# Block kernel: earlier start of the up-projection's first products, and rescheduled operand loads and paired last phase in the down-projection

A Trainium2 kernel in Tile, reviewed for correctness before it was run.

## The reference

~~~python
import jax, jax.numpy as jnp
from jax import lax
import numpy as np
D_MODEL = 1024
BATCH = 1
SEQ = 1024
DEPTH = 1
ATT_HEADS = 8
HEAD_DIM = 64
D_ATT = ATT_HEADS * HEAD_DIM
Q_BLOCK = 128
ATT_SCALE = HEAD_DIM ** -0.5
FORGET_BIAS_MEAN = 2.0
D_CONV = 256
CONV_WIDTH = 31
POOL_WINDOWS = (2, 4, 8, 16)
N_POOL = len(POOL_WINDOWS)
POOL_GROUP = 64
D_POOL = N_POOL * POOL_GROUP
D_MIX = D_ATT + D_CONV + D_POOL
D_IN = 3 * D_ATT + ATT_HEADS + 2 * D_CONV + D_POOL
D_FF = 2816
FFN_CONV_WIDTH = 3
EPS = 1e-6
NEG = -1e30
kernel_name = 'hybrid_fox_conformer_pool_block'
def rms_norm(x, g):
    xf = x.astype(jnp.float32)
    y = xf * lax.rsqrt(jnp.mean(xf * xf, axis=-1, keepdims=True) + EPS)
    return (y * g.astype(jnp.float32)).astype(x.dtype)
def layer_norm(x, g, b):
    xf = x.astype(jnp.float32)
    mu = jnp.mean(xf, axis=-1, keepdims=True)
    var = jnp.mean(jnp.square(xf - mu), axis=-1, keepdims=True)
    y = (xf - mu) * lax.rsqrt(var + EPS)
    return (y * g.astype(jnp.float32) + b.astype(jnp.float32)).astype(x.dtype)
def causal_depthwise_conv(x, w):
    width, channels = w.shape
    return lax.conv_general_dilated(
        x, w.astype(x.dtype)[:, None, :], window_strides=(1,),
        padding=[(width - 1, 0)], dimension_numbers=('NWC', 'WIO', 'NWC'),
        feature_group_count=channels)
def forgetting_attention(q, k, v, fg_logit):
    B, S, H, Dh = q.shape
    log_f = jax.nn.log_sigmoid(fg_logit.astype(jnp.float32))
    cum = jnp.transpose(jnp.cumsum(log_f, axis=1), (0, 2, 1))
    outs = []
    for start in range(0, S, Q_BLOCK):
        end = start + Q_BLOCK
        qb = q[:, start:end]
        kb = k[:, :end]
        vb = v[:, :end]
        s = jnp.einsum('bqhd,bkhd->bhqk', qb, kb).astype(jnp.float32) * ATT_SCALE
        s = s + cum[:, :, start:end, None] - cum[:, :, None, :end]
        qi = jnp.arange(start, end)[:, None]
        ki = jnp.arange(end)[None, :]
        s = jnp.where(ki <= qi, s, NEG)
        p = jax.nn.softmax(s, axis=-1).astype(vb.dtype)
        outs.append(jnp.einsum('bhqk,bkhd->bqhd', p, vb))
    return jnp.concatenate(outs, axis=1)
def conformer_conv(u, dw_w, dw_b, ln_g, ln_b, pw_w):
    a, b = jnp.split(u, 2, axis=-1)
    h = a * jax.nn.sigmoid(b)
    h = causal_depthwise_conv(h, dw_w) + dw_b.astype(h.dtype)
    h = layer_norm(h, ln_g, ln_b)
    h = jax.nn.silu(h)
    return h @ pw_w.astype(h.dtype)
def multiscale_pool(u, pool_w, pool_scale):
    B, S, _ = u.shape
    uf = u.astype(jnp.float32)
    cs = jnp.cumsum(uf, axis=1)
    pos = jnp.arange(1, S + 1, dtype=jnp.float32)[:, None]
    diffs = []
    for g, w in enumerate(POOL_WINDOWS):
        sl = slice(g * POOL_GROUP, (g + 1) * POOL_GROUP)
        c = cs[..., sl]
        prev = jnp.pad(c, ((0, 0), (w, 0), (0, 0)))[:, :S]
        mean = (c - prev) / jnp.minimum(pos, float(w))
        diffs.append(mean - uf[..., sl])
    d = jnp.stack(diffs, axis=2)
    y = jnp.einsum('bsgc,gcd->bsgd', d, pool_w.astype(jnp.float32))
    y = y.reshape(B, S, D_POOL) * pool_scale.astype(jnp.float32)
    return y.astype(u.dtype)
def setup_inputs(seed: int = 0) -> dict:
    key = jax.random.key(seed)
    ks = jax.random.split(key, 20)
    f32 = jnp.float32
    L = DEPTH
    def nrm(k, shape, scale):
        return jax.random.normal(k, shape, f32) * scale
    return {
        'x': nrm(ks[0], (BATCH, SEQ, D_MODEL), 1.0),
        'norm1_g': 1.0 + nrm(ks[1], (L, D_MODEL), 0.02),
        'w_in': nrm(ks[2], (L, D_MODEL, D_IN), D_MODEL ** -0.5),
        'b_f': FORGET_BIAS_MEAN + nrm(ks[3], (L, ATT_HEADS), 0.5),
        'q_norm_g': 1.0 + nrm(ks[4], (L, HEAD_DIM), 0.02),
        'k_norm_g': 1.0 + nrm(ks[5], (L, HEAD_DIM), 0.02),
        'conv_dw_w': nrm(ks[6], (L, CONV_WIDTH, D_CONV), CONV_WIDTH ** -0.5),
        'conv_dw_b': nrm(ks[7], (L, D_CONV), 0.02),
        'conv_ln_g': 1.0 + nrm(ks[8], (L, D_CONV), 0.02),
        'conv_ln_b': nrm(ks[9], (L, D_CONV), 0.02),
        'conv_pw_w': nrm(ks[10], (L, D_CONV, D_CONV), D_CONV ** -0.5),
        'pool_w': nrm(ks[11], (L, N_POOL, POOL_GROUP, POOL_GROUP), POOL_GROUP ** -0.5),
        'pool_scale': 1.0 + nrm(ks[12], (L, D_POOL), 0.1),
        'w_out': nrm(ks[13], (L, D_MIX, D_MODEL), D_MIX ** -0.5),
        'norm2_g': 1.0 + nrm(ks[14], (L, D_MODEL), 0.02),
        'w_up': nrm(ks[15], (L, D_MODEL, 2 * D_FF), D_MODEL ** -0.5),
        'ffn_dw_w': nrm(ks[16], (L, FFN_CONV_WIDTH, 2 * D_FF), FFN_CONV_WIDTH ** -0.5),
        'w_down': nrm(ks[17], (L, D_FF, D_MODEL), D_FF ** -0.5),
    }
def reference(x, norm1_g, w_in, b_f, q_norm_g, k_norm_g, conv_dw_w, conv_dw_b,
              conv_ln_g, conv_ln_b, conv_pw_w, pool_w, pool_scale, w_out,
              norm2_g, w_up, ffn_dw_w, w_down):
    B, S, _ = x.shape
    for l in range(DEPTH):
        h = rms_norm(x, norm1_g[l])
        proj = h @ w_in[l].astype(h.dtype)
        o = 0
        q = proj[..., o:o + D_ATT]; o += D_ATT
        k = proj[..., o:o + D_ATT]; o += D_ATT
        v = proj[..., o:o + D_ATT]; o += D_ATT
        fg = proj[..., o:o + ATT_HEADS]; o += ATT_HEADS
        conv_in = proj[..., o:o + 2 * D_CONV]; o += 2 * D_CONV
        pool_in = proj[..., o:o + D_POOL]
        q = rms_norm(q.reshape(B, S, ATT_HEADS, HEAD_DIM), q_norm_g[l])
        k = rms_norm(k.reshape(B, S, ATT_HEADS, HEAD_DIM), k_norm_g[l])
        v = v.reshape(B, S, ATT_HEADS, HEAD_DIM)
        fg = fg + b_f[l].astype(fg.dtype)
        att = forgetting_attention(q, k, v, fg).reshape(B, S, D_ATT)
        conv = conformer_conv(conv_in, conv_dw_w[l], conv_dw_b[l],
                              conv_ln_g[l], conv_ln_b[l], conv_pw_w[l])
        pool = multiscale_pool(pool_in, pool_w[l], pool_scale[l])
        mix = jnp.concatenate([att, conv, pool], axis=-1)
        x = x + mix @ w_out[l].astype(mix.dtype)
        h2 = rms_norm(x, norm2_g[l])
        up = h2 @ w_up[l].astype(h2.dtype)
        up = causal_depthwise_conv(up, ffn_dw_w[l])
        gate, val = jnp.split(up, 2, axis=-1)
        x = x + (jax.nn.silu(gate) * val) @ w_down[l].astype(up.dtype)
    return x
_drawn_inputs = setup_inputs
def setup_inputs(seed=0):
    import zlib
    import numpy as np
    out = dict(_drawn_inputs(seed))
    spreads = {}
    factors = {'norm1_g': 3.933,
     'q_norm_g': 8.0,
     'k_norm_g': 8.0,
     'conv_dw_b': 4.931,
     'conv_ln_g': 26.554,
     'conv_ln_b': 24.68,
     'norm2_g': 4.339}
    for name, (base, spread) in spreads.items():
        noise = np.random.default_rng([zlib.crc32(name.encode()), seed]).standard_normal(out[name].shape)
        drawn = base * np.exp(spread * noise) if base else spread * noise
        out[name] = __import__('jax').numpy.asarray(drawn.astype(out[name].dtype))
    for name, factor in factors.items():
        out[name] = (out[name] * factor).astype(out[name].dtype)
    return out
~~~

## The kernel before

This version passed the check below.

Parts that the change does not touch are left out, as marked.

~~~python
from contextlib import ExitStack
import concourse.bass as bass
import concourse.tile as tile
from concourse import mybir
from concourse.masks import make_identity
from concourse._compat import with_exitstack
F32 = mybir.dt.float32
F32R = mybir.dt.float32r
BF16 = mybir.dt.bfloat16
AF = mybir.ActivationFunctionType
ALU = mybir.AluOpType
AX = mybir.AxisListType
PSUM = bass.MemoryType.PSUM
P = 128
S = 1024
D = 1024
NT = S // P
KT = D // P
H = 8
DH = 64
D_IN = 2312
C_V, C_A, C_B, C_P = 1024, 1544, 1800, 2056
D_FF = 2816
NF = D_FF // P
CW = 31
PAD = CW - 1
EPS = 1e-6
BIG = 1e30
PC_G1, PC_CB, PC_LG, PC_LB, PC_PS = 0, 8, 10, 12, 14
PC_QG, PC_KG, PC_DW, PC_FW, PC_BF = 16, 17, 18, 80, 212
PC_N = 220
@with_exitstack
def tile_hybrid_block(ctx: ExitStack, tc: tile.TileContext, x: bass.AP, xT: bass.AP, prm: bass.AP,
# ... lines 34 to 37 left out
    right = dict(side="right")
    def split(dst_hi, dst_lo, src, lo=None):
        nc.scalar.copy(out=dst_hi, in_=src)
        (lo or nc.vector).tensor_tensor(out=dst_lo, in0=src, in1=dst_hi.bitcast(F32), op=ALU.subtract)
    def mm3(ps, a_hi, a_lo, b_hi, b_lo, first, last, more=False):
        nc.tensor.matmul(ps, a_hi, b_hi, start=first, stop=False, skip_group_check=more)
        nc.tensor.matmul(ps, a_hi, b_lo, start=False, stop=False, skip_group_check=more)
        nc.tensor.matmul(ps, a_lo, b_hi, start=False, stop=last, skip_group_check=more)
    const = ctx.enter_context(tc.tile_pool(name="const", bufs=1, **left))
    mxa = ctx.enter_context(tc.tile_pool(name="mxa", bufs=2, **left))
    s8 = ctx.enter_context(tc.tile_pool(name="s8", bufs=6, **right))
    par = const.tile([P, PC_N], F32, name="par")
# ... lines 50 to 52 left out
    ident = const.tile([P, P], F32, name="ident")
    make_identity(nc, ident)
    sel = const.tile([64, H], F32R, name="sel")
    nc.vector.tensor_tensor(out=sel, in0=ident[0:64, 0:8], in1=ident[0:64, 32:40], op=ALU.add)
    ident_b = const.tile([P, P], BF16, name="ident_b")
    nc.vector.tensor_copy(out=ident_b, in_=ident)
    mask_b = const.tile([P, P], BF16, name="mask_b")
# ... lines 60 to 62 left out
    nhalf = const.tile([P, H], F32, name="nhalf")
    nc.vector.memset(nhalf, -0.5)
    nqg = const.tile([P, 1], F32, name="nqg")
# ... lines 66 to 70 left out
    cumx = cum_ctx.enter_context(tc.tile_pool(name="cump", bufs=1, **right)).tile([64, S], F32R, name="cumx")
    rstd = const.tile([P, NT], F32, name="rstd")
    pa = ExitStack()
    hp = pa.enter_context(tc.tile_pool(name="hp", bufs=1, **left))
    wp = pa.enter_context(tc.tile_pool(name="wp", bufs=16, **left))
    tp_ = pa.enter_context(tc.tile_pool(name="tp_", bufs=3, **left))
    pa2 = ExitStack()
    rp = pa2.enter_context(tc.tile_pool(name="rp", bufs=5, **right))
    sp = pa2.enter_context(tc.tile_pool(name="sp", bufs=2, **right))
    psS_ctx = ExitStack()
    psS = psS_ctx.enter_context(tc.tile_pool(name="psS", bufs=2, space=PSUM))
    pmm = pa.enter_context(tc.tile_pool(name="pmm", bufs=4, space=PSUM))
    ptp = pa.enter_context(tc.tile_pool(name="ptp", bufs=2, space=PSUM))
    def raw(shape, name):
        t = rp.tile([P, 1056], F32, name=name, tag="raw")
        return t[0:shape[0], 0:shape[1]]
    def mmps():
        return pmm.tile([P, 512], F32, name="mm", tag="mm")
    def tpps():
        return ptp.tile([P, 512], F32, name="tp", tag="tp")
    hT = [[hp.tile([P, S], F32R, name=f"h{p}_{k}") for k in range(KT)] for p in "hl"]
# ... lines 92 to 104 left out
    def load_w(k, c0, widths, lo=None):
# ... lines 106 to 109 left out
        for w in widths:
            t = wp.tile([P, 2, 264], F32R, name="w", tag="w")
# ... lines 112 to 114 left out
    mcp = [mxa.tile([P, 4, 512], F32, name=f"mcp{g}", tag="mx") for g in range(2)]
    u = s8.tile([P, 2, 1056], F32, name="u", tag="s8")
    acc = s8.tile([P, 2, 1056], F32, name="acc", tag="s8")
    vv = [s8.tile([P, 2112], F32, name=f"v{i}", tag="s8")[:, 0:2048].rearrange("p (t c) -> p t c", t=NT)
          for i in range(2)]
    rb = s8.tile([P, 2112], F32, name="rb", tag="s8")[:, 0:S]
    put = s8.tile([P, 2, 1056], F32, name="pu", tag="s8")
    xst = [v.rearrange("p t c -> p (t c)")[:, a * D:(a + 1) * D] for v in vv for a in range(2)]
    pd = sp.tile([P, 2, 16], F32, name="pd", bufs=1)
    pw_hl = sp.tile([P, 2, 2, P], F32R, name="pw_hl", bufs=1)
    cw_hl = sp.tile([P, 2, 2, 256], F32R, name="cw_hl", bufs=1)
    fgt = sp.tile([P, NT, H], F32, name="fgt", bufs=1)
# ... lines 127 to 154 left out
    ones = sp.tile([P, P], F32, name="ones", bufs=1)
    nc.vector.memset(ones, 1.0)
    ssq = sp.tile([P, NT], F32, name="ssq", bufs=1)
# ... lines 158 to 168 left out
    def pool_work():
        pos = sp.tile([P, 16], F32, name="pos", bufs=1)
        nc.gpsimd.iota(pos, pattern=[[1, 16]], base=1, channel_multiplier=0,
                       allow_small_or_imprecise_dtypes=True)
        invw = sp.tile([P, 2], F32, name="invw", bufs=1)
# ... lines 174 to 179 left out
        for i in range(2):
# ... lines 181 to 194 left out
            m16 = sp.tile([P, 16], F32, name="m16")
# ... lines 196 to 202 left out
            for half in range(2):
                dhl = sp.tile([P, 2, 512], F32R, name="dhl", tag="shl")
# ... lines 205 to 210 left out
    def taps(c):
        for half in range(2):
            o = half * 512
            a = acc[:, c, o:o + 512]
            nc.vector.tensor_scalar(out=a, in0=u[:, c, o:o + 512], scalar1=pc(PC_DW + c * CW),
                                    scalar2=pc(PC_CB + c), op0=ALU.mult, op1=ALU.add)
            yield
            for j in range(1, CW):
                nc.vector.scalar_tensor_tensor(out=a, in0=u[:, c, o + j:o + j + 512],
                                               scalar=pc(PC_DW + c * CW + j), in1=a, op0=ALU.mult, op1=ALU.add)
                yield
    def conv_tail(half):
        o = half * 512
        yt = raw((P, S), "y").rearrange("p (t c) -> p t c", t=4)
        for t in range(4):
# ... lines 226 to 229 left out
            st = sp.tile([P, 6], F32, name="st")
            nc.vector.bn_stats(out=st, in_=ps[:, 0:256])
            mv = sp.tile([P, 2], F32, name="mv")
            nc.vector.bn_aggr(out=mv, in_=st)
            rs = sp.tile([P, 1], F32, name="rs")
            rsqrt(rs, mv[:, 1:2], 1.0, 1)
            nc.vector.tensor_scalar(out=yt[:, t, :], in0=ps[:, 0:256], scalar1=mv[:, 0:1], scalar2=rs, op0=ALU.subtract,
                                    op1=ALU.mult)
            yield
        shl = []
        for c in range(2):
# ... lines 241 to 245 left out
            s_ = sp.tile([P, 2, 512], F32R, name="s_", tag="shl")
            split(s_[:, 0], s_[:, 1], sf)
            shl.append(s_)
            yield
        for n in range(2):
            ps = tpps()
            for c in range(2):
                mm3(ps, cw_hl[:, 0, c, n * P:(n + 1) * P], cw_hl[:, 1, c, n * P:(n + 1) * P],
                    shl[c][:, 0], shl[c][:, 1], c == 0, c == 1)
            nc.vector.tensor_copy(out=mcp[half][:, n, :], in_=ps)
# ... lines 256 to 267 left out
    fps = {(f, half): mmps() if f[0] == "a" else psS.tile([P, 512], F32, name="s", tag="s")
           for f in early for half in range(2)}
    for k in range(KT):
        load_w(k, C_A, (256, 256))
        load_xT(k)
        for f in early:
            for half in range(2):
                feat_mm(fps[f, half], f, k, half)
    for t in range(NT):
        x_stats(t)
    for k in range(KT):
# ... lines 279 to 295 left out
    nc.sync.dma_start(out=cwr, in_=conv_pw.rearrange("(c p) n -> p c n", p=P))
    split(cw_hl[:, 0], cw_hl[:, 1], cwr)
    pwr = raw((P, 256), "pwr").rearrange("p (c n) -> p c n", c=2)
    nc.vector.memset(pwr, 0.0)
    for g in range(4):
        ps_ = slice((g % 2) * 64, (g % 2) * 64 + 64)
        nc.sync.dma_start(out=pwr[ps_, g // 2, (g % 2) * 64:(g % 2) * 64 + 64], in_=pool_w[g])
    split(pw_hl[:, 0], pw_hl[:, 1], pwr)
    tok_chunks = [(C_V, 256), (C_V + 256, 264), (0, 256), (512, 256), (256, 256), (768, 256)]
    qk = {}
    def tok_mm(c0, w, t):
        ps = mmps()
        ts = slice(t * P, (t + 1) * P)
        for k in range(KT):
            w_ = wt[(c0, k)]
            mm3(ps[:, 0:w], hhi[k][:, ts], hlo[k][:, ts], w_[:, 0, 0:w], w_[:, 1, 0:w], k == 0, k == KT - 1)
        return ps
    def gate_cumsum():
        fz = sp.tile([P, NT * H], F32, name="fz", bufs=1)
        z = fgt.rearrange("p t h -> p (t h)")
        nc.vector.scalar_tensor_tensor(out=fz, in0=z, scalar=-1.0, in1=z, op0=ALU.mult, op1=ALU.max)
        nc.scalar.activation(out=fz, in_=fz, func=AF.Exp, scale=-1.0)
        nc.vector.tensor_scalar(out=fz, in0=fz, scalar1=1.0, scalar2=None, op0=ALU.add)
        nc.scalar.activation(out=fz, in_=fz, func=AF.Ln)
        nc.vector.scalar_tensor_tensor(out=fz, in0=z, scalar=0.0, in1=fz, op0=ALU.min, op1=ALU.subtract)
        lf = raw((H, S), "lf")
        for half in range(2):
# ... lines 323 to 327 left out
        cum = raw((H, S), "cum")
        nc.vector.tensor_tensor_scan(out=cum, data0=lf, data1=lf, initial=0.0, op0=ALU.add, op1=ALU.min)
        nc.vector.memset(cumx.bitcast(F32), 0.0)
        nc.vector.tensor_copy(out=cumx[0:H], in_=cum)
        nc.vector.tensor_tensor(out=cumx[32:32 + H], in0=cum, in1=cumx[0:H].bitcast(F32), op=ALU.subtract)
    qkT = {}
    qkp_ctx = ExitStack()
    rows = [slice(0, 64), slice(64, 128)]
    def prep_pair(pr, bank):
        ch, off = pr // 2, (pr % 2) * P
        tl = []
        for e in range(2):
            tl.append([qkp.tile([P, S], F32R, name=n, tag=n) for n in ("qT", "kh", "kl")])
            qkT[2 * pr + e] = tl[e]
        for src in range(2):
            for half in range(2):
                ps = bank()
                sl = slice(half * 512, half * 512 + 512)
                for j in range(4):
                    nc.tensor.transpose(out=ps[:, j * P:(j + 1) * P],
                                        in_=qk[src, ch][:, half * 4 + j, off:off + P], identity=ident)
                for e in range(2):
                    r, o = rows[e], rows[1 - e]
                    qT, kh, kl = tl[e]
                    hi, lo, gain = (qT, qT, nqg[r]) if src == 0 else (kh, kl, par[r, PC_KG:PC_KG + 1])
                    ro = o if src == 0 else r
                    nc.scalar.activation(out=hi[r, sl], in_=ps[r, :], func=AF.Copy, scale=gain)
                    nc.vector.scalar_tensor_tensor(out=lo[ro, sl], in0=ps[r, :], scalar=gain,
                                                   in1=hi[r, sl].bitcast(F32), op0=ALU.mult, op1=ALU.subtract)
                    if src == 1:
                        for t in (kh, kl):
                            nc.sync.dma_start(out=t[o, sl].bitcast(F32), in_=t[r, sl].bitcast(F32))
# ... lines 360 to 362 left out
    for ci, (c0, w) in enumerate(tok_chunks):
        if ci >= 2:
            dst = s8.tile([P, 2112], F32, name="qk", tag="s8")[:, 0:2048].rearrange("p (t c) -> p t c", t=NT)
            qk[ci % 2, (ci - 2) // 2] = dst
        if ci == 4:
# ... lines 368 to 370 left out
            qkp = qkp_ctx.enter_context(tc.tile_pool(name="qkp", bufs=3, **right))
            bg = prep_pair(0, tpps)
        for t in range(NT):
            ps = tok_mm(c0, w, t)
            if ci + 2 < len(tok_chunks):
                load_w(t, tok_chunks[ci + 2][0], (256,), nc.gpsimd)
            if ci < 2:
                nc.scalar.activation(out=vv[ci][:, t, :], in_=ps[:, 0:256], func=AF.Copy, scale=rstd[:, t:t + 1])
                if ci == 1:
                    nc.vector.scalar_tensor_tensor(out=fgt[:, t, :], in0=ps[:, 256:264],
                                                   scalar=rstd[:, t:t + 1],
                                                   in1=par[:, PC_BF:PC_BF + H], op0=ALU.mult, op1=ALU.add)
                step(3)
            else:
                sq = tp_.tile([P, DH], F32, name="sq")
                ss = tp_.tile([P, 4], F32, name="ss")
# ... lines 387 to 391 left out
                nc.vector.tensor_tensor(out=dst[:, t, :].rearrange("p (h d) -> p h d", d=DH),
                                        in0=ps[:, 0:256].rearrange("p (h d) -> p h d", d=DH),
                                        in1=ss[:, :, None].broadcast_to([P, 4, DH]), op=ALU.mult)
                step(3 if ci < 4 else 1)
        if ci == 1:
            gate_cumsum()
# ... lines 398 to 400 left out
    mxb = ctx.enter_context(tc.tile_pool(name="mxb", bufs=4, **left))
    matt = [mxb.tile([P, 4, 512], F32, name=f"matt{g}", tag="mx") for g in range(2)]
    pb = ExitStack()
    bp = pb.enter_context(tc.tile_pool(name="bp", bufs=2, **left))
    psT = pb.enter_context(tc.tile_pool(name="psT", bufs=3, space=PSUM))
    psX = pb.enter_context(tc.tile_pool(name="psX", bufs=1, space=PSUM))
    psF = pb.enter_context(tc.tile_pool(name="psF", bufs=2, space=PSUM))
    def xbank():
        return psX.tile([P, 512], F32, name="px", tag="px")
    def fbank():
        return psF.tile([P, 512], F32, name="f", tag="f")
    hd = {}
    def prep_head(h):
        vhl = bp.tile([P, NT, P], F32R, name="vhl")
        src = vv[h // 4][:, :, (h % 4) * DH:(h % 4) * DH + DH]
        split(vhl[:, :, 0:DH], vhl[:, :, DH:P], src, nc.gpsimd)
        ck = bp.tile([P, S], F32, name="ck")
        for half in range(2):
            ps = fbank()
            sl = slice(half * 512, half * 512 + 512)
            nc.tensor.matmul(ps, sel[:, h:h + 1].broadcast_to([64, P]), cumx[:, sl], start=True, stop=True)
            nc.scalar.copy(out=ck[:, sl], in_=ps)
        hd[h] = (vhl, ck)
    pr_t = {}
    def scores(h, g):
        qT, kh, kl = qkT[h]
        vhl, ck = hd[h]
        for i in (2 * g, 2 * g + 1):
            n = (i + 1) * P
            pt = bp.tile([P, 256 * (g + 1)], F32, name=f"p{g}", bufs=2)
            m = bp.tile([P, 2], F32, name="m", bufs=8)
            init = 3e38
            for c0 in range(0, n, 512):
                c1 = min(n, c0 + 512)
                ps = psS.tile([P, 512], F32, name="s", tag="s")
                for b, part in enumerate((kh, kl)):
                    nc.tensor.matmul(ps[:, 0:c1 - c0], qT[:, i * P:(i + 1) * P], part[:, c0:c1], start=b == 0,
                                     stop=b == 1 and c1 < n)
                if c1 == n:
                    nc.tensor.matmul(ps[:, n - P - c0:n - c0], ident_b, mask_b, start=False, stop=True)
                mc = m[:, c0 // 512:c0 // 512 + 1]
                nc.vector.tensor_tensor_reduce(out=pt[:, c0:c1], in0=ps[:, 0:c1 - c0], in1=ck[:, c0:c1], scale=1.0,
                                               scalar=init, op0=ALU.add, op1=ALU.min, accum_out=mc)
                init = mc
            l = bp.tile([P, 2], F32, name="l", bufs=8)
# ... lines 446 to 450 left out
    def values(h, g):
# ... lines 452 to 454 left out
        for jj in range(g + 1):
            ps = psT.tile([P, 512], F32, name="t", tag="t")
            j0, j1 = 2 * jj, 2 * jj + 1
            srcs = [(p0, j0), (p1, j0), (p1, j1)] if jj == g else [(p0, j0), (p1, j0), (p0, j1), (p1, j1)]
            for a, (p, j) in enumerate(srcs):
                nc.tensor.transpose(out=ps[:, a * P:(a + 1) * P], in_=p[:, j * P:(j + 1) * P], identity=ident)
            n = len(srcs) * P
            pt = bp.tile([P, 2, 512], F32R, name="pt", bufs=4)
            split(pt[:, 0, 0:n], pt[:, 1, 0:n], ps[:, 0:n])
            c = 512 - n if jj == g else 0
            for b in range(2):
                if jj == 0 and b == 1:
                    pt0 = pt
                else:
                    nc.tensor.matmul(po[:, 0:256], vhl[:, j0, :], pt[:, b, 0:256], start=jj + b == 0, stop=False)
                nc.tensor.matmul(po[:, c:256], vhl[:, j1, :], pt[:, b, 256:n], start=False, stop=False)
        nc.tensor.matmul(po[:, 0:256], vhl[:, 0, :], pt0[:, 1, 0:256], start=False, stop=True)
        r = slice((h % 2) * 64, (h % 2) * 64 + 64)
        tmp = bp.tile([P, 256], F32, name="at")
        nc.scalar.copy(out=tmp[r, :], in_=po[64:128, 0:256])
        o = (g % 2) * 256
        nc.vector.tensor_tensor(out=matt[g // 2][r, h // 2, o:o + 256], in0=po[0:64, 0:256], in1=tmp[r, :], op=ALU.add)
    x2 = [None] * 4
    wo = {}
    def load_wo(half, k0, pool, bufs=2):
        sl = slice(half * 512, half * 512 + 512)
        for a in range(2):
            t = s8.tile([P, 2112], F32R, name="wo", tag="s8")[:, 0:2048].rearrange("p (k a n) -> p k a n", k=2, a=2)
            for b in range(2):
                k = k0 + 2 * a + b
                wr = pool.tile([P, 512], F32, name="wor", bufs=bufs)
                nc.sync.dma_start(out=wr, in_=w_out[k * P:(k + 1) * P, sl])
                split(t[:, b, 0], t[:, b, 1], wr, nc.gpsimd)
                wo[k, half] = t[:, b]
    def x2_slice(t, half):
        return x2[t // 2][:, (t % 2) * D + half * 512:(t % 2) * D + half * 512 + 512]
    def mix_mm(ps, m, half, k0):
        for n in range(4):
            w = wo[k0 + n, half]
            mm3(ps, m[:, 0, n, :], m[:, 1, n, :], w[:, 0], w[:, 1], n == 0, n == 3)
    def mix_out(g, half):
        for t in range(4 * g, 4 * g + 4):
            m = bp.tile([P, 2, 4, P], F32R, name="ms", bufs=1)
            o = (t % 4) * P
            split(m[:, 0], m[:, 1], mcp[g][:, :, o:o + P], nc.gpsimd)
            xr = bp.tile([P, 512], F32, name="wor")
            sl = slice(half * 512, half * 512 + 512)
            nc.sync.dma_start(out=xr, in_=x[t * P:(t + 1) * P, sl])
            ps = fbank()
            mix_mm(ps, m, half, 4)
            nc.vector.tensor_tensor(out=x2_slice(t, half), in0=ps, in1=xr, op=ALU.add)
            yield
    def mix_work():
        x2[0] = mxb.tile([P, 2048], F32, name="x2", tag="mx")
        x2[1] = mxb.tile([P, 2048], F32, name="x2", tag="mx")
        load_wo(0, 4, bp)
        yield from mix_out(0, 0)
        while not prep_done[0]:
            yield
        load_wo(1, 4, bp)
        yield from mix_out(0, 1)
        x2[2] = mxa.tile([P, 2048], F32, name="x2", tag="mx")
        x2[3] = s8.tile([P, 2112], F32, name="x2s", tag="s8")[:, 0:2048]
        yield from mix_out(1, 0)
        load_wo(0, 0, bp)
        yield from mix_out(1, 1)
    prep_done = [False]
    fill = mix_work()
    stages = [(h, g) for h in range(H) for g in (3, 0, 2, 1)]
    LOOK = 3
    prep_head(0)
    for st in stages[:LOOK]:
        scores(*st)
    pp = None
    for n, (h, g) in enumerate(stages):
        if n % 4 == 0 and h + 1 < H:
            prep_head(h + 1)
        if n + LOOK < len(stages):
            scores(*stages[n + LOOK])
        if n % 8 == 1 and h + 2 < H:
            pp = prep_pair(h // 2 + 1, fbank)
        if pp is not None:
            next(pp, None)
            prep_done[0] |= h == 5 and n % 8 == 7
        values(h, g)
        if n >= 4 and (n % 2 == 0 or prep_done[0]):
            next(fill, None)
    for _ in fill:
# ... lines 543 to 548 left out
    hp2 = mlp.enter_context(tc.tile_pool(name="hp2", bufs=8, **left))
    wx = mlp.enter_context(tc.tile_pool(name="wx", bufs=1, **left))
    ps_ctx = ExitStack()
    psE = ps_ctx.enter_context(tc.tile_pool(name="psE", bufs=1, space=PSUM))
    pcx = ExitStack()
    cp = pcx.enter_context(tc.tile_pool(name="cp", bufs=2, **left))
    psC = pcx.enter_context(tc.tile_pool(name="psC", bufs=2, space=PSUM))
    psD = pcx.enter_context(tc.tile_pool(name="psD", bufs=2, space=PSUM))
    x2d = tc.dram_tile([NT, P, D], F32, name="x2d")
    gd = tc.dram_tile([NF, P, S], F32, name="gd")
    def slot(pool, tag, name, dtype=F32):
        n = 2112 if tag == "s8" else 2048
        return pool.tile([P, n], dtype, name=name, tag=tag)[:, 0:2048].rearrange("p (q n) -> p q n", q=4)
    def hx(name, dtype=F32):
        return slot(hp2, "hx", name, dtype)
    hq = {q: hx(f"h{q}") for q in ("11", "21")}
    T = {q: (hx(f"t{q}h", F32R), hx(f"t{q}l", F32R)) for q in ("11", "21")}
    hq.update({q: hx(f"h{q}") for q in ("2", "3")})
    T["22"] = (slot(s8, "s8", "t22h", F32R), slot(mxa, "mx", "t22l", F32R))
    def sub(out, a, b):
        nc.vector.tensor_tensor(out=out, in0=a, in1=b, op=ALU.subtract)
    g2b = cp.tile([P, D], F32, name="g2b", bufs=1)
    nc.sync.dma_start(out=g2b, in_=g2)
    ms = {}
    def mix_att(t, half):
        g, o = t // 4, (t % 4) * P
        if half == 0:
            ms[t] = cp.tile([P, 2, 4, P], F32R, name="ms", bufs=3)
            split(ms[t][:, 0], ms[t][:, 1], matt[g][:, :, o:o + P])
        ps = psC.tile([P, 512], F32, name="c", tag="c")
        mix_mm(ps, ms[t], half, 0)
        xs = x2_slice(t, half)
        nc.vector.tensor_tensor(out=xs, in0=ps, in1=xs, op=ALU.add)
    raws, hl = {}, {}
    def load_up(f):
        raws[f] = slot(wx, "wx", "wur")
        nc.sync.dma_start(out=raws[f], in_=w_up[f].rearrange("p q k n -> p q (k n)"))
    def split_raw(f):
        hi = slot(mxb, "mx", "wuh", F32R)
        lo = slot(mxb, "mx", "wul", F32R)
        split(hi[:, 0:3], lo[:, 0:3], raws[f][:, 0:3])
        hl[f] = [(hi, lo)]
    SKEW = 2
    load_up(0)
    load_wo(1, 0, cp, 4)
    for t in range(SKEW):
        mix_att(t, 0)
    for t in range(NT):
        mix_att(t, 1)
        if t + SKEW < NT:
            mix_att(t + SKEW, 0)
        xh = cp.tile([P, D], F32, name="xh")
        xs = x2[t // 2][:, (t % 2) * D:(t % 2) * D + D]
        nc.gpsimd.dma_start(out=x2d[t], in_=xs)
        ss = cp.tile([P, 1], F32, name="ss2")
        nc.scalar.activation(out=xh, in_=xs, func=AF.Square, accum_out=ss)
        rsqrt(ss, ss, D, 1)
        nc.vector.scalar_tensor_tensor(out=xh, in0=xs, scalar=ss, in1=g2b, op0=ALU.mult, op1=ALU.mult)
        ts = slice((t % 4) * P, (t % 4) * P + P)
        pq = []
        for q in range(2):
            ps = psD.tile([P, 512], F32, name="d", tag="d")
# ... lines 611 to 614 left out
        if t < 4:
            for q, quad in enumerate(("11", "21")):
                hi, lo = T[quad]
                split(hi[:, :, ts], lo[:, :, ts], pq[q])
                nc.scalar.copy(out=hq[quad][:, :, ts], in_=pq[q])
        else:
            t1, t2, t3, t4 = [hq[q][:, :, ts] for q in ("11", "2", "3", "21")]
            nc.scalar.copy(out=t3, in_=pq[0])
            sub(t1, pq[0], t1)
            hi, lo = T["22"]
            split(hi[:, :, ts], lo[:, :, ts], pq[1])
            sub(t2, pq[1], t1)
            sub(t3, pq[1], t3)
            sub(t4, t4, t2)
        if t == 3:
            split_raw(0)
    pcx.close()
    ep = mlp.enter_context(tc.tile_pool(name="ep", bufs=4, **left))
    psO = ps_ctx.enter_context(tc.tile_pool(name="psO", bufs=1, space=PSUM))
    def ex(name, dtype=F32):
        return slot(ep, "ep", name, dtype)
    ws = {}
    def add_sums(f):
        r = raws[f]
        s = ws[f] = ex("ws")
        nc.vector.tensor_tensor(out=s[:, 0], in0=r[:, 3], in1=r[:, 2], op=ALU.add)
        sub(s[:, 1], s[:, 0], r[:, 0])
        sub(s[:, 2], r[:, 0], r[:, 3])
        sub(s[:, 3], r[:, 1], s[:, 1])
    def split_sums(f):
        hi, lo = ex("wsh", F32R), ex("wsl", F32R)
        split(hi, lo, ws[f])
        hl[f].append((hi, lo))
    def prod(ps, side, i, q, first, last):
        (hi, lo), (th, tl) = side, T[q]
        for k in range(4):
            ks = slice(k * P, k * P + P)
            mm3(ps, hi[:, i, ks], lo[:, i, ks], th[:, k], tl[:, k], first and k == 0, last and k == 3, True)
    def taps3(ac, us, e, f):
        w0 = PC_FW + (e * NF + f) * 3
        nc.scalar.activation(out=ac, in_=us, func=AF.Copy, scale=pc(w0 + 2))
        for j in (1, 2):
            nc.vector.scalar_tensor_tensor(out=ac[:, j:S], in0=us[:, 0:S - j], scalar=pc(w0 + 2 - j), in1=ac[:, j:S],
                                           op0=ALU.mult, op1=ALU.add)
    def make_T(q, src, *homes_):
        hi, lo = [slot(*home, f"t{q}{n}", F32R) for home, n in zip(homes_, "hl")]
        split(hi, lo, src)
        T[q] = (hi, lo)
    def up(f):
        pool = (psE, psO)[f % 2]
        b1, b2, b3 = [pool.tile([P, 512], F32, name=n, tag=n) for n in ("b1", "b2", "b3")]
        raw_hl = hl[f][0]
        u = ex("u").rearrange("p (e h) n -> p e (h n)", e=2)
        ug, uv = u[:, 0], u[:, 1]
        h0, h1 = slice(0, 512), slice(512, 1024)
        prod(b1, raw_hl, 0, "11", True, True)
        nc.scalar.copy(out=ug[:, h0], in_=b1)
        prod(b2, raw_hl, 1, "21", True, True)
        nc.vector.tensor_tensor(out=ug[:, h0], in0=ug[:, h0], in1=b2, op=ALU.add)
        if f == 0:
            add_sums(0)
            split_sums(0)
            make_T("2", hq["2"], (s8, "s8"), (s8, "s8"))
            make_T("1", hq["11"], (s8, "s8"), (s8, "s8"))
            make_T("3", hq["3"], (s8, "s8"), (mxa, "mx"))
            make_T("4", hq["21"], (hp2, "hx"), (hp2, "hx"))
        sums = hl[f][1]
        prod(b1, sums, 1, "2", False, True)
        nc.scalar.copy(out=ug[:, h1], in_=b1)
        prod(b3, sums, 0, "1", True, True)
        nc.scalar.copy(out=uv[:, h1], in_=b3)
        if f + 1 < NF:
            load_up(f + 1)
            split_raw(f + 1)
            add_sums(f + 1)
        prod(b1, sums, 2, "3", False, True)
        nc.vector.tensor_tensor(out=uv[:, h1], in0=uv[:, h1], in1=b1, op=ALU.add)
        prod(b3, sums, 3, "22", False, True)
        nc.vector.tensor_tensor(out=ug[:, h1], in0=ug[:, h1], in1=b3, op=ALU.add)
        if f + 1 < NF:
            split_sums(f + 1)
        a = hx("ac").rearrange("p (e h) n -> p e (h n)", e=2)
        taps3(a[:, 0], ug, 0, f)
        nc.scalar.activation(out=a[:, 0], in_=a[:, 0], func=AF.Silu)
        prod(b1, raw_hl, 2, "4", False, True)
        nc.scalar.copy(out=uv[:, h0], in_=b1)
        taps3(a[:, 1], uv, 1, f)
        nc.gpsimd.tensor_tensor(out=a[:, 1], in0=a[:, 1], in1=a[:, 0], op=ALU.mult)
# ... lines 703 to 706 left out
    NH = NF // 2
    psX = mlp.enter_context(tc.tile_pool(name="psX", bufs=1, space=PSUM, reuse_waits="tile"))
    X = [psX.tile([P, 512], F32, name=f"x{t}") for t in range(4)]
    Y = [psX.tile([P, 512], F32, name=f"y{t}") for t in range(4)]
    halves = (slice(0, 512), slice(512, 1024))
    def ga(dst, q, n):
        f = n + NH * (q[1] == "2")
        nc.sync.dma_start(out=dst, in_=gd[f][:, halves[q[0] == "2"]])
    def wb(dst, q, n):
        f = n + NH * (q[0] == "2")
        nc.sync.dma_start(out=dst, in_=w_down[f * P:(f + 1) * P, halves[q[1] == "2"]])
    def raw4(n):
        return slot(*((wx, "wx") if n % 3 == 0 else (ep, "ep")), "dr")
    def packed(per, count, names):
        got = []
        for n in range(count):
            if n % per == 0:
                pool, tag = next(names)
                cur = slot(pool, tag, "res")
            w = 4 // per
            got.append(cur[:, (n % per) * w:(n % per) * w + w])
        return got
    homes = iter([(s8, "s8")] * 6 + [(hp2, "hx")] * 8 + [(mxa, "mx")] * 2 + [(ep, "ep")] * 2)
    def load_acc(th, dh):
        t = slot(*next(homes), "acc")
        for j in range(4):
            nc.sync.dma_start(out=t[:, j], in_=x2d[th * 4 + j][:, halves[dh]])
        return t
    def add_to(acc, banks):
        for t in range(4):
            with tc.high_priority():
                nc.vector.tensor_tensor(out=acc[:, t], in0=acc[:, t], in1=banks[t], op=ALU.add)
    def store(acc, th, dh):
        for t in range(4):
            nc.gpsimd.dma_start(out=out[(th * 4 + t) * P:(th * 4 + t + 1) * P, halves[dh]], in_=acc[:, t])
    def step_mm(banks, h, i, first, last):
        hi, lo = h
        for t in range(4):
            ts = slice(t * P, t * P + P)
            mm3(banks[t], hi[:, i, ts], lo[:, i, ts], hi[:, i + 1], lo[:, i + 1], first, last, True)
    def hilo():
        return slot(mxb, "mx", "dh", F32R), slot(mxb, "mx", "dl", F32R)
    raw_t, st, ab, a11 = {}, [], [], []
    def load(p, n):
        r = raw_t[p, n] = slot(*raw_home[len(raw_t) % 3], "dr")
        if p == "a":
            ga(r[:, 0], "11", n)
            wb(r[:, 1], "11", n)
            ga(r[:, 2], "12", n)
            wb(r[:, 3], "21", n)
        elif p == "b":
            ga(r[:, 0], "22", n)
            ga(ab[n][:, 0], "21", n)
            wb(r[:, 1], "11", n)
            wb(ab[n][:, 1], "12", n)
            ga(a11[n][:, 0], "11", n)
            wb(r[:, 2], "22", n)
        elif p == "c":
            ga(r[:, 0], "12", n)
            wb(r[:, 1], "22", n)
        else:
            ga(r[:, 0], "22", n)
            wb(r[:, 1], "21", n)
    def prep(p, n):
        r = raw_t[p, n]
        if p == "b":
            nc.vector.tensor_tensor(out=r[:, 0], in0=r[:, 0], in1=ab[n][:, 0], op=ALU.add)
            sub(r[:, 1], ab[n][:, 1], r[:, 1])
            sub(st[n][:, 0], r[:, 0], a11[n][:, 0])
            sub(st[n][:, 1], r[:, 2], r[:, 1])
        elif p == "c":
            sub(r[:, 0], r[:, 0], st[n][:, 0])
            sub(ab[n][:, 0], a11[n][:, 0], ab[n][:, 0])
            sub(ab[n][:, 1], r[:, 1], ab[n][:, 1])
        elif p == "d":
            sub(r[:, 1], r[:, 1], st[n][:, 1])
        h = hilo()
        if p == "a":
            split(h[0], h[1], r)
        elif p == "d":
            split(h[0][:, 0:2], h[1][:, 0:2], r[:, 0:2])
        else:
            split(h[0][:, 0:2], h[1][:, 0:2], st[n] if p == "b" else ab[n])
            split(h[0][:, 2:4], h[1][:, 2:4], r[:, 0:2])
        return h
    raw_home = ((wx, "wx"), (ep, "ep"), (ep, "ep"))
    steps = [(p, n) for p in "abcd" for n in range(NH)]
    AHEAD, ready = 2, None
    order = ctx.enter_context(tc.manual_schedule(engines={mybir.EngineType.SP}))
    for i in range(-AHEAD, len(steps)):
        if i == 0:
            st += packed(2, NH, homes)
            ab += packed(2, NH, homes)
            a11 += packed(4, NH, homes)
        if 0 <= i + AHEAD < len(steps):
            load(*steps[i + AHEAD])
        if 0 <= i + 1 < len(steps):
            ready = prep(*steps[i + 1])
        if i < 0:
            h = ready
            continue
        p, n = steps[i]
        if (p, n) == ("a", NH - 4):
            acc11 = load_acc(0, 0)
        if (p, n) == ("b", NH - 4):
            acc12 = load_acc(0, 1)
            acc22 = load_acc(1, 1)
        if (p, n) == ("d", 0):
            homes = iter([(s8, "s8")])
            acc21 = load_acc(1, 0)
        last = n == NH - 1
        step_mm(X, h, 0, (p, n) == ("a", 0), last)
        if p != "d":
            step_mm(Y, h, 2, n == 0 and p in "ab", last)
        h = ready
        if last:
            if p == "a":
                add_to(acc11, X)
                add_to(acc11, Y)
                store(acc11, 0, 0)
            elif p == "b":
                add_to(acc12, X)
                add_to(acc22, Y)
            elif p == "c":
                add_to(acc22, X)
                store(acc22, 1, 1)
                add_to(acc12, Y)
                store(acc12, 0, 1)
            else:
                add_to(acc21, X)
                store(acc21, 1, 0)
    mlp.close()
_INS = ["x", "xT", "prm", "g2", "w_in", "conv_pw", "pool_w", "w_out", "w_up", "w_down"]
_OUTS = [((1024, 1024), "float32")]
def _layout(i):
    import numpy as np
    def cols(a):
        return np.asarray(a).reshape(-1, P).T
    x = np.asarray(i["x"])[0]
    prm = np.concatenate([
        cols(i["norm1_g"][0]), cols(i["conv_dw_b"][0]), cols(i["conv_ln_g"][0]), cols(i["conv_ln_b"][0]),
        cols(i["pool_scale"][0]),
        cols(np.tile(np.asarray(i["q_norm_g"][0]), 2)), cols(np.tile(np.asarray(i["k_norm_g"][0]), 2)),
        np.asarray(i["conv_dw_w"][0]).reshape(CW, 2, P).transpose(2, 1, 0).reshape(P, 2 * CW),
        np.asarray(i["ffn_dw_w"][0]).reshape(3, 2 * NF, P).transpose(2, 1, 0).reshape(P, 6 * NF),
        np.tile(np.asarray(i["b_f"][0])[None], (P, 1)),
    ], axis=1)
    return {
# ... lines 855 to 857 left out
        "g2": np.tile(np.asarray(i["norm2_g"][0])[None], (P, 1)),
# ... lines 859 to 866 left out
def kernel(**inputs):
# ... lines 868 to 872 left out
    laid = _layout(inputs)
    nc = _bacc.Bacc("TRN2", target_bir_lowering=False, num_devices=1)
    arrays, args = {}, []
    for name in _INS:
        a = _np.ascontiguousarray(laid[name])
        arrays[f"in_{name}_dram"] = a
        args.append(nc.dram_tensor(f"in_{name}_dram", a.shape, _mybir.dt.from_np(a.dtype), kind="ExternalInput").ap())
    for i, (shape, dtype) in enumerate(_OUTS):
        dt = _mybir.dt.from_np(_np.dtype(dtype))
        args.append(nc.dram_tensor(f"out_{i}_dram", shape, dt, kind="ExternalOutput").ap())
    with _tile.TileContext(nc, schedule_with_timeline_sim=True) as tc:
        tile_hybrid_block(tc, *args)
    r = _run(nc, [arrays], core_ids=[0])
    got = tuple(r.results[0][f"out_{i}_dram"] for i in range(len(_OUTS)))
    return got[0].reshape(1, S, D)
~~~

## The change

The change fills idle engine time at two phase boundaries. The first two products of up-block 0, its weight sums and three quarters of the splits of three transformed operands are now traced before the last token tile is normalised. In the down-projection, the resident `ab` and `a11` operands are streamed in through a queue, one or two loads per step from phase a onward, instead of arriving in a burst with phase b. Phase d handles two contraction blocks per step, and `acc21` is fetched earlier into a slot that is already free.

~~~diff
--- before.py
+++ after.py
@@ -564,10 +564,8 @@
     hq = {q: hx(f"h{q}") for q in ("11", "21")}
     T = {q: (hx(f"t{q}h", F32R), hx(f"t{q}l", F32R)) for q in ("11", "21")}
     hq.update({q: hx(f"h{q}") for q in ("2", "3")})
     T["22"] = (slot(s8, "s8", "t22h", F32R), slot(mxa, "mx", "t22l", F32R))
-    def sub(out, a, b):
-        nc.vector.tensor_tensor(out=out, in0=a, in1=b, op=ALU.subtract)
     g2b = cp.tile([P, D], F32, name="g2b", bufs=1)
     nc.sync.dma_start(out=g2b, in_=g2)
     ms = {}
     def mix_att(t, half):
@@ -587,17 +585,27 @@
         hi = slot(mxb, "mx", "wuh", F32R)
         lo = slot(mxb, "mx", "wul", F32R)
         split(hi[:, 0:3], lo[:, 0:3], raws[f][:, 0:3])
         hl[f] = [(hi, lo)]
-    SKEW = 2
-    load_up(0)
-    load_wo(1, 0, cp, 4)
-    for t in range(SKEW):
-        mix_att(t, 0)
-    for t in range(NT):
-        mix_att(t, 1)
-        if t + SKEW < NT:
-            mix_att(t + SKEW, 0)
+    def sub(out, a, b):
+        nc.vector.tensor_tensor(out=out, in0=a, in1=b, op=ALU.subtract)
+    ws = {}
+    def add_sums(f, s):
+        r = raws[f]
+        ws[f] = s
+        nc.vector.tensor_tensor(out=s[:, 0], in0=r[:, 3], in1=r[:, 2], op=ALU.add)
+        sub(s[:, 1], s[:, 0], r[:, 0])
+        sub(s[:, 2], r[:, 0], r[:, 3])
+        sub(s[:, 3], r[:, 1], s[:, 1])
+    def prod(ps, side, i, q, first, last):
+        (hi, lo), (th, tl) = side, T[q]
+        for k in range(4):
+            ks = slice(k * P, k * P + P)
+            mm3(ps, hi[:, i, ks], lo[:, i, ks], th[:, k], tl[:, k], first and k == 0, last and k == 3, True)
+    def psum(f):
+        pool = psE if f % 2 == 0 else psO
+        return [pool.tile([P, 512], F32, name=n, tag=n) for n in ("b1", "b2", "b3")]
+    def h2T(t):
         xh = cp.tile([P, D], F32, name="xh")
         xs = x2[t // 2][:, (t % 2) * D:(t % 2) * D + D]
         nc.gpsimd.dma_start(out=x2d[t], in_=xs)
         ss = cp.tile([P, 1], F32, name="ss2")
@@ -625,69 +633,74 @@
             split(hi[:, :, ts], lo[:, :, ts], pq[1])
             sub(t2, pq[1], t1)
             sub(t3, pq[1], t3)
             sub(t4, t4, t2)
+    SKEW = 2
+    load_up(0)
+    load_wo(1, 0, cp, 4)
+    for t in range(SKEW):
+        mix_att(t, 0)
+    for t in range(NT):
+        mix_att(t, 1)
+        if t + SKEW < NT:
+            mix_att(t + SKEW, 0)
+        if t == NT - 1:
+            bank0 = psum(0)
+            prod(bank0[0], hl[0][0], 0, "11", True, True)
+            prod(bank0[1], hl[0][0], 1, "21", True, True)
+            T["2"] = (slot(s8, "s8", "t2h", F32R), slot(s8, "s8", "t2l", F32R))
+            T["1"] = (slot(s8, "s8", "t1h", F32R), slot(s8, "s8", "t1l", F32R))
+            T["3"] = (slot(s8, "s8", "t3h", F32R), slot(mxa, "mx", "t3l", F32R))
+            for q, src in (("2", "2"), ("1", "11"), ("3", "3")):
+                split(T[q][0][:, :, 0:384], T[q][1][:, :, 0:384], hq[src][:, :, 0:384])
+        h2T(t)
         if t == 3:
             split_raw(0)
+            add_sums(0, slot(mxb, "mx", "ws"))
     pcx.close()
     ep = mlp.enter_context(tc.tile_pool(name="ep", bufs=4, **left))
     psO = ps_ctx.enter_context(tc.tile_pool(name="psO", bufs=1, space=PSUM))
     def ex(name, dtype=F32):
         return slot(ep, "ep", name, dtype)
-    ws = {}
-    def add_sums(f):
-        r = raws[f]
-        s = ws[f] = ex("ws")
-        nc.vector.tensor_tensor(out=s[:, 0], in0=r[:, 3], in1=r[:, 2], op=ALU.add)
-        sub(s[:, 1], s[:, 0], r[:, 0])
-        sub(s[:, 2], r[:, 0], r[:, 3])
-        sub(s[:, 3], r[:, 1], s[:, 1])
     def split_sums(f):
         hi, lo = ex("wsh", F32R), ex("wsl", F32R)
         split(hi, lo, ws[f])
         hl[f].append((hi, lo))
-    def prod(ps, side, i, q, first, last):
-        (hi, lo), (th, tl) = side, T[q]
-        for k in range(4):
-            ks = slice(k * P, k * P + P)
-            mm3(ps, hi[:, i, ks], lo[:, i, ks], th[:, k], tl[:, k], first and k == 0, last and k == 3, True)
     def taps3(ac, us, e, f):
         w0 = PC_FW + (e * NF + f) * 3
         nc.scalar.activation(out=ac, in_=us, func=AF.Copy, scale=pc(w0 + 2))
         for j in (1, 2):
             nc.vector.scalar_tensor_tensor(out=ac[:, j:S], in0=us[:, 0:S - j], scalar=pc(w0 + 2 - j), in1=ac[:, j:S],
                                            op0=ALU.mult, op1=ALU.add)
-    def make_T(q, src, *homes_):
-        hi, lo = [slot(*home, f"t{q}{n}", F32R) for home, n in zip(homes_, "hl")]
-        split(hi, lo, src)
-        T[q] = (hi, lo)
     def up(f):
-        pool = (psE, psO)[f % 2]
-        b1, b2, b3 = [pool.tile([P, 512], F32, name=n, tag=n) for n in ("b1", "b2", "b3")]
+        b1, b2, b3 = bank0 if f == 0 else psum(f)
         raw_hl = hl[f][0]
         u = ex("u").rearrange("p (e h) n -> p e (h n)", e=2)
         ug, uv = u[:, 0], u[:, 1]
         h0, h1 = slice(0, 512), slice(512, 1024)
-        prod(b1, raw_hl, 0, "11", True, True)
+        if f > 0:
+            prod(b1, raw_hl, 0, "11", True, True)
         nc.scalar.copy(out=ug[:, h0], in_=b1)
-        prod(b2, raw_hl, 1, "21", True, True)
+        if f > 0:
+            prod(b2, raw_hl, 1, "21", True, True)
         nc.vector.tensor_tensor(out=ug[:, h0], in0=ug[:, h0], in1=b2, op=ALU.add)
         if f == 0:
-            add_sums(0)
             split_sums(0)
-            make_T("2", hq["2"], (s8, "s8"), (s8, "s8"))
-            make_T("1", hq["11"], (s8, "s8"), (s8, "s8"))
-            make_T("3", hq["3"], (s8, "s8"), (mxa, "mx"))
-            make_T("4", hq["21"], (hp2, "hx"), (hp2, "hx"))
+            r = slice(384, 512)
+            split(T["2"][0][:, :, r], T["2"][1][:, :, r], hq["2"][:, :, r])
+            split(T["1"][0][:, :, r], T["1"][1][:, :, r], hq["11"][:, :, r])
+            split(T["3"][0][:, :, r], T["3"][1][:, :, r], hq["3"][:, :, r])
+            T["4"] = (hx("t4h", F32R), hx("t4l", F32R))
+            split(*T["4"], hq["21"])
         sums = hl[f][1]
         prod(b1, sums, 1, "2", False, True)
         nc.scalar.copy(out=ug[:, h1], in_=b1)
         prod(b3, sums, 0, "1", True, True)
         nc.scalar.copy(out=uv[:, h1], in_=b3)
         if f + 1 < NF:
             load_up(f + 1)
             split_raw(f + 1)
-            add_sums(f + 1)
+            add_sums(f + 1, ex("ws"))
         prod(b1, sums, 2, "3", False, True)
         nc.vector.tensor_tensor(out=uv[:, h1], in0=uv[:, h1], in1=b1, op=ALU.add)
         prod(b3, sums, 3, "22", False, True)
         nc.vector.tensor_tensor(out=ug[:, h1], in0=ug[:, h1], in1=b3, op=ALU.add)
@@ -745,9 +758,13 @@
             ts = slice(t * P, t * P + P)
             mm3(banks[t], hi[:, i, ts], lo[:, i, ts], hi[:, i + 1], lo[:, i + 1], first, last, True)
     def hilo():
         return slot(mxb, "mx", "dh", F32R), slot(mxb, "mx", "dl", F32R)
-    raw_t, st, ab, a11 = {}, [], [], []
+    raw_t, st, ab, a11, res_q = {}, [], [], [], []
+    def load_res(count):
+        for _ in range(min(count, len(res_q))):
+            f, *a = res_q.pop(0)
+            f(*a)
     def load(p, n):
         r = raw_t[p, n] = slot(*raw_home[len(raw_t) % 3], "dr")
         if p == "a":
             ga(r[:, 0], "11", n)
@@ -755,19 +772,17 @@
             ga(r[:, 2], "12", n)
             wb(r[:, 3], "21", n)
         elif p == "b":
             ga(r[:, 0], "22", n)
-            ga(ab[n][:, 0], "21", n)
             wb(r[:, 1], "11", n)
-            wb(ab[n][:, 1], "12", n)
-            ga(a11[n][:, 0], "11", n)
             wb(r[:, 2], "22", n)
         elif p == "c":
             ga(r[:, 0], "12", n)
             wb(r[:, 1], "22", n)
         else:
-            ga(r[:, 0], "22", n)
-            wb(r[:, 1], "21", n)
+            for j in range(min(2, NH - n)):
+                ga(r[:, 2 * j], "22", n + j)
+                wb(r[:, 2 * j + 1], "21", n + j)
     def prep(p, n):
         r = raw_t[p, n]
         if p == "b":
             nc.vector.tensor_tensor(out=r[:, 0], in0=r[:, 0], in1=ab[n][:, 0], op=ALU.add)
@@ -778,29 +793,33 @@
             sub(r[:, 0], r[:, 0], st[n][:, 0])
             sub(ab[n][:, 0], a11[n][:, 0], ab[n][:, 0])
             sub(ab[n][:, 1], r[:, 1], ab[n][:, 1])
         elif p == "d":
-            sub(r[:, 1], r[:, 1], st[n][:, 1])
+            for j in range(min(2, NH - n)):
+                sub(r[:, 2 * j + 1], r[:, 2 * j + 1], st[n + j][:, 1])
         h = hilo()
-        if p == "a":
-            split(h[0], h[1], r)
-        elif p == "d":
-            split(h[0][:, 0:2], h[1][:, 0:2], r[:, 0:2])
+        if p in "ad":
+            q = 4 if p == "a" or n + 1 < NH else 2
+            split(h[0][:, 0:q], h[1][:, 0:q], r[:, 0:q])
         else:
             split(h[0][:, 0:2], h[1][:, 0:2], st[n] if p == "b" else ab[n])
             split(h[0][:, 2:4], h[1][:, 2:4], r[:, 0:2])
         return h
     raw_home = ((wx, "wx"), (ep, "ep"), (ep, "ep"))
-    steps = [(p, n) for p in "abcd" for n in range(NH)]
+    steps = [(p, n) for p in "abc" for n in range(NH)] + [("d", n) for n in range(0, NH, 2)]
     AHEAD, ready = 2, None
     order = ctx.enter_context(tc.manual_schedule(engines={mybir.EngineType.SP}))
     for i in range(-AHEAD, len(steps)):
         if i == 0:
             st += packed(2, NH, homes)
             ab += packed(2, NH, homes)
             a11 += packed(4, NH, homes)
+            for n in range(NH):
+                res_q += [(ga, ab[n][:, 0], "21", n), (wb, ab[n][:, 1], "12", n), (ga, a11[n][:, 0], "11", n)]
         if 0 <= i + AHEAD < len(steps):
             load(*steps[i + AHEAD])
+        if i >= 0:
+            load_res(1 + i % 2)
         if 0 <= i + 1 < len(steps):
             ready = prep(*steps[i + 1])
         if i < 0:
             h = ready
@@ -810,12 +829,14 @@
             acc11 = load_acc(0, 0)
         if (p, n) == ("b", NH - 4):
             acc12 = load_acc(0, 1)
             acc22 = load_acc(1, 1)
-        if (p, n) == ("d", 0):
-            homes = iter([(s8, "s8")])
+        if (p, n) == ("c", NH - 4):
+            homes = iter([(mxa, "mx")])
             acc21 = load_acc(1, 0)
-        last = n == NH - 1
+        last = i + 1 == len(steps) or steps[i + 1][0] != p
+        if p == "d" and n + 1 < NH:
+            step_mm(X, h, 2, False, last)
         step_mm(X, h, 0, (p, n) == ("a", 0), last)
         if p != "d":
             step_mm(Y, h, 2, n == 0 and p in "ab", last)
         h = ready
~~~

## The check

The check is the build for the chip, then a run in the instruction-level simulator with its race detector on. The run must end, and the outputs must be finite and agree with the reference within bounds. The ways it can end:

A. it passes
B. a data race: two accesses to the same memory (SBUF, PSUM or DRAM) that nothing orders, a PSUM bank conflict among them
C. a semaphore race: a wait that different increments can meet, or an increment or clear that is not ordered with a wait and can change what the wait sees
D. deadlock or hang: instructions wait on each other for ever, whether the build finds the cycle, the simulator stops, or the run times out
E. NaN or inf turns up in an output or on the way
F. wrong values: finite, but they differ from the reference by more than the check allows
G. a read of memory that was never written or still holds another tile's data, or an access out of bounds
H. the build refuses the kernel: no space, an operand or instruction that the hardware rules do not allow, or a check of the builder such as low-precision accumulation
I. the chip stops the program with an error

## The review, before the run

**Resident loads against their readers (least trust).** Before the change, `load("b", n)` wrote `ab[n][:, 0]`, `ab[n][:, 1]` and `a11[n][:, 0]` two steps ahead. Now `res_q` holds three entries per n, and `load_res(1 + i % 2)` drains it. With `NF = 22`, `NH` is 11, so there are 33 entries.

- `prep("b", n)` is `steps[11 + n]`, and `prep(*steps[i + 1])` traces it at i = 10 + n, after that trip's `load_res`.
- Loads issued by the end of trip i number (i + 1) + floor((i + 1) / 2). Block n needs 3(n + 1).
- n = 0: i = 10, 16 issued, 3 needed.
- n = 8: i = 18, 28 issued, 27 needed.
- n = 9: i = 19, 30 issued, 30 needed. This is exact.
- n = 10: i = 20, 21 + 10 = 31 issued, 33 needed. This is two short.

The missing entries are `(wb, ab[10][:, 1], "12", 10)` and `(ga, a11[10][:, 0], "11", 10)`. Both are traced at i = 21.

At i = 20, `sub(r[:, 1], ab[n][:, 1], r[:, 1])` and `sub(st[n][:, 0], r[:, 0], a11[n][:, 0])` already read them. Dependencies follow trace order, so the late DMAs become writes after those reads. They are ordered, so this is not a race, but the order is wrong.

`ab[10]` sits alone in an `hx` slot, and only its first half has been loaded. `a11[10]` is the third quarter of a tile in `mxa`, where only quarters 0 and 1 are written. Both slots were used in the up phase, so the bytes still belong to earlier tiles. The simulator refuses such a read.

**`s8` at t = 7.** `t22h`, `x2s` and four `wo` tiles fill six slots. The `wo` tiles free after `mix_att(7, 1)`, which serves `t2h`, `t2l`, `t1h` and `t1l`. `t3h` must wait for `x2s`, whose last readers are in `h2T(7)`, traced later. Those readers (the `x2d` DMA, Square and the `xh` product) need nothing from `T["3"]`, so they can be scheduled ahead. There is no cycle.

**`mxb`.** At t = 3, `matt[0]`, `x2[0]` and `x2[1]` are finished, giving three slots for `wuh`, `wul` and `ws`. `split_raw(1)` then takes the slots of `matt[1]` and `ws`. Safe.

**`ep` and `hx` in the up phase.** `u`, `wsh`, `wsl` and `ws1` fit four `ep` slots. `t4h` and `t4l` take slots freed by the splits of `hq["2"]`, `hq["11"]` and `hq["3"]`. Safe.

**Early products.** `T["11"]` and `T["21"]` are complete after t = 3. Columns 0:384 of the three sources are final after t = 6, and 384:512 are split in `up(0)`. `T["4"]` is split whole, after `hq["21"]` is final. Safe.

**PSUM.** `psum(0)` takes `psE` only. psE 3 + psC 2 + psD 2 is seven banks, as before. `psO` is not evaluated for f = 0. The Trainium skill's PSUM page says a `first_mm` matmul clears the written bits over its whole bank. Each of these tiles has its own bank, and the start flags per bank keep their order.

**Phase d.** The pairs cover n = 0, 2, …, 10, and the odd tail splits only two quarters. `step_mm(X, h, 2, False, last)` is skipped at n = 10, and `last` is true only on the final step of a phase. Safe.

**`acc21`.** It takes an `mxa` slot at ("c", 7). `acc11` left one after its store at the end of phase a, and `a11[8..10]` holds the other. Safe.

**SP order.** Every slot that a queued load waits for is freed by work traced earlier, so in-order SP does not close a cycle. Raw tiles still need one `wx` and two `ep` slots at most.

**Numerics.** The splits are the same elementwise operations in two pieces, so nothing changes there.

Chances: A 3%, B 2%, C 1%, D 3%, E 2%, F 6%, G 80%, H 2%, I 1%.

Forecast: G

## The result

The version read memory that it had not written, or went out of bounds.

~~~text
RuntimeError: Attempt to read data for sbuf tensor res_8595 (id: 948) accessed memory that's potentially conflicting with
  - ac_8532 (line 561, id: 932)
~~~

## The repair

A later version passed the same check. Against the failing version:

~~~diff
--- before.py
+++ after.py
@@ -812,19 +812,19 @@
         if i == 0:
             st += packed(2, NH, homes)
             ab += packed(2, NH, homes)
             a11 += packed(4, NH, homes)
             for n in range(NH):
                 res_q += [(ga, ab[n][:, 0], "21", n), (wb, ab[n][:, 1], "12", n), (ga, a11[n][:, 0], "11", n)]
         if 0 <= i + AHEAD < len(steps):
             load(*steps[i + AHEAD])
         if i >= 0:
-            load_res(1 + i % 2)
+            load_res(2 if i >= NH else 1 + i % 2)
         if 0 <= i + 1 < len(steps):
             ready = prep(*steps[i + 1])
         if i < 0:
             h = ready
             continue
         p, n = steps[i]
         if (p, n) == ("a", NH - 4):
             acc11 = load_acc(0, 0)
         if (p, n) == ("b", NH - 4):
~~~

## Why

The fault is the drain rate of the new queue, `load_res(1 + i % 2)`. It is too slow for the last block that reads the queued operands.

`NF` is 22, so `NH` is 11. Each block puts three entries on `res_q`: `ab[n][:, 0]`, `ab[n][:, 1]` and `a11[n][:, 0]`, 33 in all. Trips from i = 0 issue 1, 2, 1, 2, …, so (i + 1) + floor((i + 1) / 2) have been issued by the end of trip i.

`("b", n)` is `steps[11 + n]`, and `ready = prep(*steps[i + 1])` traces its preparation in trip i = 10 + n, just after that trip's `load_res`. It needs the first 3(n + 1) entries.

- n = 9, i = 19: 30 issued, 30 needed.
- n = 10, i = 20: 31 issued, 33 needed.

The 31st entry is the load of `ab[10][:, 0]`. The loads of `ab[10][:, 1]` and `a11[10][:, 0]` are traced only in trip 21. In trip 20 the first instruction of `prep("b", 10)` finds its operand. The next, `sub(r[:, 1], ab[n][:, 1], r[:, 1])`, reads a quarter of the tile that no instruction traced so far has written. Tile orders accesses as the code traces them, so the late DMA is placed after this read.

The message fits this operand. `homes` gives six `s8` tiles to `st`, then six `hx` tiles to `ab`, then two `hx` tiles and one `mxa` tile to `a11`. `ab[10]` therefore lies in the sixth `ab` tile, named `res`, in pool `hp2`. The conflicting tile is an `ac`, which in the printed code only `a = hx("ac")` creates, in the same pool. `a11[10]` lies in `mxa`, so it cannot be the read that the tool named.

The repair is one line, `load_res(2 if i >= NH else 1 + i % 2)`. Up to i = 10 it issues the same 16 entries, and from i = 11 it issues two per trip. By trip 10 + n it has issued 16 + 2n, capped at 33, against 3n + 3 needed. For n = 9 all 33 are out, so every load is traced before `prep("b", 10)`.

This cures the fault, because the data is now loaded before it is used; no check is silenced. The early up-block products, the paired phase d and the earlier `acc21` are unchanged in the version that passed, so they did not cause the failure.

The message gives neither the block index nor the instruction. Those come from the count. It does not show whether the read of the second short operand, `a11[10]`, was reached, and whether that read would also have been refused was not seen.

## On a chip

Yes, by the code: the subtractions for block 10 of phase b would take stale bytes from the up phase, and phases c and d would reuse the spoilt `st[10]`. The output would then be wrong, and nothing shown says that the chip itself would object to such a read. This was not run on a chip.

## The review in hindsight

The review named both the fault and the letter. The deciding step was counting issued entries against needed ones at the trip where `prep` is traced, carried to the last block: "n = 10: i = 20, 21 + 10 = 31 issued, 33 needed. This is two short." A check that stopped at n = 9 would have found exactly 30 against 30 and passed it.

It then ruled out a race by noting that dependencies follow trace order, and it placed `ab[10]` in an `hx` slot whose bytes belong to an earlier tile. The tool's message shows just that, a `res` tile against an `ac` tile. The areas it closed as safe (`s8`, `mxb`, PSUM, phase d, `acc21`) are untouched in the version that passed. No real flaw shows.

## What to carry to other kernels

When loads move from a fixed place beside their consumer to a queue drained at a set rate, compare cumulative issues with cumulative needs at every trip that consumes them, the last such trip included. A lead of 13 entries at the first consumer here became a deficit of two at the eleventh, because each block needs three and the drain averages one and a half. Under a framework that takes dependencies from trace order, a load traced after its reader is ordered behind it and cannot supply it, so that pair is not a race, and the reader meets the slot's old bytes, which the simulator refused here.
